# A change to a kernel

A Trainium2 kernel in raw Bass. Each change is traced through the code before it is run; then its result is given, and at the end why.

## The inputs

From the reference program:

~~~python
D_MODEL = 1024
BATCH = 1
SEQ = 1024
DEPTH = 1
ML_H = 4
ML_HD = D_MODEL // 8
ML_W = ML_H * ML_HD
ML_CONV = 4
ML_CHUNK = 64
ATT_H = 8
ATT_KV = 2
ATT_HD = 64
ATT_W = ATT_H * ATT_HD
WINDOW = 128
ATT_BLOCK = WINDOW
ROPE_THETA = 10000.0
MIX_W = ML_W + ATT_W
IN_COLS = 4 * ML_W + 2 * ML_H + ATT_W + 2 * ATT_KV * ATT_HD
D_FF = 2816
FFN_CONV = 3
N_MOD = 6
RMS_EPS = 1e-6
HEAD_DIM = 64
N_Q_HEADS = 8
N_KV_HEADS = 2
Q_PER_KV = N_Q_HEADS // N_KV_HEADS
ATTN_WIDTH = N_Q_HEADS * HEAD_DIM
KV_WIDTH = N_KV_HEADS * HEAD_DIM
ROPE_PAIRS = HEAD_DIM // 4
Q_BLOCK = 128
POOL_WINDOWS = (2, 4, 8, 16)
N_POOL_GROUPS = len(POOL_WINDOWS)
POOL_WIDTH = D_MODEL - ATTN_WIDTH
POOL_GROUP_DIM = POOL_WIDTH // N_POOL_GROUPS
MIX_WIDTH = ATTN_WIDTH + POOL_WIDTH
IN_WIDTH = ATTN_WIDTH + 2 * KV_WIDTH + POOL_WIDTH
D_FF_2 = ((8 * D_MODEL // 3 + 255) // 256) * 256
GRID_W = 64
EPS = 1e-6
_drawn_inputs = setup_inputs
def setup_inputs(seed=0):
    out = dict(first_inputs(seed))
    for name, value in second_inputs(seed + 1).items():
        if name != "x":
            out[name + "_2"] = value
    return out
def setup_inputs(seed=0):
    import zlib
    import numpy as np
    out = dict(_drawn_inputs(seed))
    spreads = {}
    factors = {'pre_mix_g': 3.751,
     'ml_conv_b': 8.0,
     'ml_i_b': 200.0,
     'ml_norm_g': 7.46,
     'attn_sinks': 8.0,
     'attn_norm_g': 4.042,
     'post_mix_g': 3.787,
     'pre_ffn_g': 2.773,
     'ffn_conv_b': 6.994,
     'post_ffn_g': 3.962,
     'norm1_g_2': 2.774,
     'q_norm_g_2': 8.0,
     'k_norm_g_2': 8.0,
     'pool_b_2': 6.442,
     'pool_scale_2': 3.127,
     'norm2_g_2': 7.709}
    for name, (base, spread) in spreads.items():
        noise = np.random.default_rng([zlib.crc32(name.encode()), seed]).standard_normal(out[name].shape)
        drawn = base * np.exp(spread * noise) if base else spread * noise
        out[name] = __import__('jax').numpy.asarray(drawn.astype(out[name].dtype))
    for name, factor in factors.items():
        out[name] = (out[name] * factor).astype(out[name].dtype)
    return out
~~~

## The kernel

This version passes the check below. Parts that the changes do not touch are left out, as marked.

~~~python
import math
from contextlib import ExitStack
import concourse.bass as bass
from concourse import mybir
F32 = mybir.dt.float32
F32R = mybir.dt.float32r
ALU = mybir.AluOpType
ACT = mybir.ActivationFunctionType
AX = mybir.AxisListType
P = 128
D = 1024
T = 1024
DK = D // P
NB = T // P
HALF = 512
FF = 2816
FT = FF // P
ML_H = 4
# ... lines 19 to 22 left out
SC = 0.125
# ... lines 24 to 47 left out
class At:
    def __init__(self, off, i=None, per=0):
        self.off, self.i, self.per = off, i, per
    def __add__(self, k):
        return At(self.off + k, self.i, self.per)
    def val(self, mul=1, add=0):
        return self.off * mul + add if self.i is None else self.i * (self.per * mul) + (self.off * mul + add)
    def half(self, mul=1, add=0):
        return At(self.off // 2, self.i, self.per // 2).val(mul, add)
# ... lines 57 to 73 left out
    def wait(self, back=0):
# ... lines 75 to 79 left out
def block_kernel(nc, a, out):
    ctx = ExitStack()
    with ctx:
# ... lines 83 to 108 left out
        with nc.sbuf_tensor("selF", [P, ML_H, P], F32) as select_rows, nc.sbuf_tensor("bandR", [P, 2, 2 * P], F32R) as bandR, \
             nc.sbuf_tensor("gateR", [P, 2, DK, 64], F32R) as gateR, nc.sbuf_tensor("gateF", [P, DK, 64], F32) as gateF:
# ... lines 111 to 126 left out
        cbuf = sb("cbuf", [P, 4, T])
# ... lines 128 to 145 left out
        ps = [ctx.enter_context(nc.psum_tensor(f"ps{i}", [P, T], F32)) for i in range(4)]
        up, down = ps[0:2], ps[2:4]
# ... lines 148 to 291 left out
        band = gateF[:, :, :].rearrange("p a b -> p (a b)").rearrange("p (b k) -> p b k", b=2)
        csil, sinks, qg, kg = small[:, 0:8], small[:, 8:16], small[:, 16:17], small[:, 17:18]
# ... lines 294 to 321 left out
        class Norm:
# ... lines 323 to 342 left out
            def act(self, act):
# ... lines 344 to 353 left out
                for k in range(DK):
                    act.wait_ge(self.scaled, last * DK + k + 1)
                    if self.shift is None:
                        ins = nc.scalar.activation(hhi[:, k, :], cbuf[:, k % 2, :], ACT.Copy)
                    else:
                        ins = nc.scalar.activation(hhi[:, k, :], cbuf[:, k % 2, :], ACT.Identity, bias=self.shift(k))
# ... lines 360 to 369 left out
            def dve(self, dve):
# ... lines 371 to 385 left out
                for k in range(DK + 1):
# ... lines 387 to 392 left out
                    if k >= 1:
                        j = k - 1
                        dve.wait_ge(self.op_hi, j + 1)
                        if self.shift is None:
                            ins = nc.vector.tensor_tensor(hlo[:, j, :], cbuf[:, j % 2, :],
                                                          hhi[:, j, :].bitcast(F32), ALU.subtract)
                        else:
                            ins = nc.vector.scalar_tensor_tensor(
# ... lines 401 to 558 left out
        class HalfNorm:
# ... lines 560 to 651 left out
            def dve_operands(self, dve, h, ks):
                tok, n0 = half(h), h * DK
                for k in ks:
# ... lines 655 to 662 left out
                    if k >= 1:
                        j = k - 1
                        dve.wait_ge(self.op_hi, n0 + j + 1)
                        if self.shift is None or self.shifted:
                            ins = nc.vector.tensor_tensor(hlo[:, j, tok], self.operand(j, tok),
                                                          hhi[:, j, tok].bitcast(F32), ALU.subtract)
                        else:
                            ins = nc.vector.scalar_tensor_tensor(
# ... lines 671 to 673 left out
            def act_operands(self, act, h, ks):
                tok = half(h)
                for k in ks:
# ... lines 677 to 681 left out
                    if self.shift is None or self.shifted:
                        ins = nc.scalar.activation(hhi[:, k, tok], self.operand(k, tok), ACT.Copy)
                    else:
                        ins = nc.scalar.activation(hhi[:, k, tok], self.operand(k, tok), ACT.Identity, bias=self.shift(k))
# ... lines 686 to 777 left out
        def exponentials(act, c):
            act.wait_ge(masked, c + 1)
            for h in range(ML_H):
                ins = nc.scalar.activation(row_bc[:, h, tok(c)], row_bc[:, h, tok(c)], ACT.Exp, bias=cols[:, 0, c, h:h + 1])
# ... lines 782 to 850 left out
        def in_act(act):
# ... lines 852 to 856 left out
            for t in range(N_IN):
# ... lines 858 to 880 left out
                elif kind == "conv":
# ... lines 882 to 886 left out
                    nc.scalar.activation(c, acc, ACT.Identity, scale=conv_w(t - 6, 3),
                                         bias=par_col("ml_conv_b", t - 6)).then_inc(tap, 1)
# ... lines 889 to 1008 left out
        def in_pool(pool):
# ... lines 1010 to 1015 left out
            def query(n):
                t = n + 2
                c, hi = cbuf[:, t % 4, :], query_hi_of[n % 2]
                pool.wait_ge(query_hi, n + 1)
                nc.gpsimd.tensor_tensor(c.bitcast(F32R), c, hi.bitcast(F32), ALU.subtract).then_inc(query_lo, 1)
# ... lines 1021 to 1031 left out
            for t in range(14, 18):
                pool.wait_ge(up_free, t + 3)
                pool.dma_start(spill[:, t - 14, :], cbuf[:, t % 4, :]).then_inc(spilled[t % 4], 16)
# ... lines 1035 to 1044 left out
        weights_, key_tok, scaled = ([work(ML_H, P) for _ in range(2)] for _ in range(3))
# ... lines 1046 to 1064 left out
        qa = ar(16, 4, T)
        ka, va = ar(32, T), ar(36, T)
# ... lines 1067 to 1069 left out
        c_turned, c_tokens, c_weights, c_values, c_gain = (
            sem("chunk_" + x) for x in ("turned", "tokens", "weights", "values", "gains"))
        c_main, c_update, c_out = (sem("chunk_" + x) for x in ("outputs", "update", "out_turned"))
        c_state, c_zero, c_last, c_den, c_sq, c_log, c_rstd, c_scaled, c_done, c_gained = (
            sem("chunk_" + x) for x in ("state", "ones", "last_head", "den", "squares", "logs", "rstd", "scaled",
                                        "done", "gained"))
        def chunk_sp(sp, first_query):
            for i in (2, 3):
                sp.wait_ge(spilled[i], 48)
                sp.dma_start(cbuf[:, i, :], spill[:, i + 2, :]).then_inc(kv_in[i - 2], 16)
# ... lines 1080 to 1131 left out
        def chunk_act(act, keys):
            def tokens(c):
                act.wait_ge(c_turned, c + 1)
                if c >= 2:
                    act.wait_ge(c_update, c - 1)
                    act.wait_ge(c_main, c - 1)
                if c < NB - 1:
                    nc.scalar.activation(key_tok[c % 2], ps_k, ACT.Copy)
                nc.scalar.activation(value_tok[c % 2][:, :, 0:P], ps_v, ACT.Copy).then_inc(c_tokens, 1)
            def squares_of(c):
                act.wait_ge(c_den, 5 * c + 5)
                act.wait_ge(c_weights, c + 1)
                for h in range(ML_H):
                    src = main_of(c, h)[:, 0:P] if h < 3 else last_head[c % 2][:, 0:P]
                    ins = nc.scalar.activation(row_bc[:, h, tok(c)], src, ACT.Square,
                                               scale=stats[c % 2][0][:, h:h + 1], accum_out=stats[c % 2][1][:, h:h + 1])
                ins.then_inc(c_sq, 1)
            def rstd(c):
                v = stats[c % 2][1]
                act.wait_ge(c_sq, c + 1)
                nc.scalar.activation(v, v, ACT.Ln, bias=eps, scale=1.0 / P).then_inc(c_log, 1)
                act.wait_ge(c_log, c + 1)
                nc.scalar.activation(v, v, ACT.Exp, scale=-0.5).then_inc(c_rstd, 1)
# ... lines 1155 to 1164 left out
        def chunk_pe(pe, keys):
# ... lines 1166 to 1186 left out
            def outputs(c):
                pe.wait_ge(c_weights, c + 1)
                pe.wait_ge(c_tokens, c + 1)
                pe.wait_ge(c_zero, 1)
                if c:
                    pe.wait_ge(c_gained, c)
                    pe.wait_ge(c_state, c)
                    pe.wait_ge(c_last, c)
                if c >= 2:
                    pe.wait_ge(c_scaled, c - 1)
                for h in range(ML_H):
                    mm = nc.tensor.matmul(main_of(c, h), weights_[c % 2][:, h, :], value_tok[c % 2][:, h, :],
                                          start=True, stop=(c == 0))
                    if c:
                        mm = nc.tensor.matmul(main_of(c, h), gained[c % 2][:, h, :], state[c % 2][:, h, :],
                                              start=False, stop=True)
                mm.then_inc(c_main, 1)
# ... lines 1204 to 1229 left out
        def chunk_dve(dve, keys):
# ... lines 1231 to 1239 left out
            def new_state(c):
                old, new = state[c % 2], state[(c + 1) % 2]
                dve.wait_ge(c_update, c + 1)
                if c == 0:
                    nc.vector.tensor_copy(new[:, 0:3, :], ps_update)
                    ins = nc.vector.tensor_copy(new[:, 3, :], ps_last_update)
                else:
                    dve.wait_ge(c_state, c)
                    for h in range(ML_H):
                        ins = nc.vector.scalar_tensor_tensor(out=new[:, h, :], in0=old[:, h, :],
                                                             scalar=decay[:, h, c:c + 1], in1=update_of(h),
                                                             op0=ALU.mult, op1=ALU.add)
                ins.then_inc(c_state, 1)
# ... lines 1253 to 1264 left out
            def scale(c):
# ... lines 1266 to 1305 left out
        def attention(name, full, stage, ka, va, mix=None, following=None):
            pad = 0 if full else P
            nkc = NB if full else 2
            wk = nkc * P
            ptile = ML_H * P
            vblocks = NB + pad // P
            kn = T + pad
            k0 = 0 if full else T
            o = k0 + 4 * kn
            khh = lflat[:, k0:k0 + 2 * kn].rearrange("p (g t) -> p g t", g=2)
            klo = lflat[:, k0 + 2 * kn:o].rearrange("p (g t) -> p g t", g=2)
# ... lines 1317 to 1319 left out
            if full:
                hidf = [v[:, :, :].rearrange("p k t -> p (k t)") for v in (hidhi, hidlo)]
                pths = [v.rearrange("p (k x) -> p k x", x=ptile) for v in (hflat[:, 0:4096], hidf[0])]
                ptls = [v.rearrange("p (k x) -> p k x", x=ptile) for v in (hflat[:, 4096:8192], hidf[1])]
                vband = None
            else:
# ... lines 1326 to 1345 stand in the diff
                def turned(self):
                    return down[0][:, :].rearrange("p (c g d) -> p c g d", g=2, d=64)
                def act_values(self, act):
                    act.wait_ge(S["vturned"], 1)
                    nc.scalar.activation(vall[:, pad // P:, :, 64:128], self.turned(), ACT.Copy).then_inc(S["vhi"], 1)
                def pool_zeros(self, pool):
                    nc.gpsimd.memset(klo[64:128, :, :].bitcast(F32), 0.0).then_inc(S["zeros"], 1)
                    pool.wait_ge(S["zeros"], 1)
                def pool_key(self, pool, g):
                    pool.wait_ge(S["keys"], 2 * g + 2)
                    nc.gpsimd.tensor_tensor(klo[0:64, g, pad:kn], ka[64 * g:64 * g + 64, :],
                                            khh[64 * g:64 * g + 64, g, pad:kn].bitcast(F32), ALU.subtract).then_inc(S["klo"], 1)
                    pool.wait_ge(S["klo"], g + 1)
                def dve_pads(self, dve):
                    nc.vector.memset(klo[0:64, :, 0:P].bitcast(F32), 0.0)
                    nc.vector.memset(khh[:, :, 0:P].bitcast(F32), 0.0)
# ... lines 1362 to 1369 stand in the diff
                                            vall[:, pad // P:, :, 64:128].bitcast(F32), ALU.subtract).then_inc(S["vlo"], 1)
                def pe(self, pe):
                    for c in range(NB):
                        mm = nc.tensor.transpose(down[0][:, c * P:(c + 1) * P], va[:, c * P:(c + 1) * P], identF[:, :])
                    mm.then_inc(S["vturned"], 1)
            lead = stage(Keys())
            ps_t = down[0]
            ps_o = [down[1][:, 0:512], down[1][:, 512:1024] if full else down[1][:, 0:512]]
# ... lines 1378 to 1387 left out
            def mixing(n, at):
                return not full and n.i is None and n.off == at
            def norm(n, e):
                return (n, e) if e < per_n else (n + 1, e - per_n)
            def unit(n, e):
                return At(n.off * per_n + e, n.i, n.per * per_n)
            def group(n, e):
                return At(n.off * 2 + e // units, n.i, n.per * 2)
            def ge(eng, s, at, add=0):
                if at.off + add > 0:
                    eng.wait_ge(s, at.val(add=add))
            def tokens(n):
                return bass.ds(n.val(P), P)
# ... lines 1401 to 1409 left out
            def gr_before(n, e):
                if e > 0:
                    return group(n, e - 1) if closes(e - 1) else None
                return None if n.off == 0 and n.i is None else group(n, 0) + (-1)
            def group_under(n, e):
                if not full:
                    return gr_before(n, e)
                if e < units and n.off == 0 and n.i is None:
                    return None
                return group(n, e) + (-1)
            def gr_closed(n, e):
                if not full:
                    return gr_before(n, e)
                return group_under(n, e) if closes(e) else None
            def side(gr):
                return (gr.off % 2) if full else 0
            parts = 4 if full else 1
            first_block = At(0)
            with nc.Block(name) as block:
                def gpsimd_program(pool):
                    def band(n):
# ... lines 1431 to 1436 stand in the diff
                            pool.wait_ge(S["vlo"], 1)
                            band(At(0))
                            mix.pool_high(pool, 0)
                    def body(n, more):
                        for e in range(per_n):
                            u, sl = unit(n, e), e % 2
                            pool.wait_ge(S["recip"], u.val(add=1))
                            q = 1 if full else 4
                            p = prob[sl].rearrange("p (r k) -> p r k", k=T // q)
                            nc.gpsimd.tensor_tensor(p, p, st[:, sl, 16:16 + q].unsqueeze(2).to_broadcast([P, q, T // q]),
                                                    ALU.mult).then_inc(S["scaled"], 1)
                            if mixing(n, 0):
                                mix.pool_high(pool, 1 + e)
                            if mixing(n, 5) and e == 0:
                                pool.wait_ge(S["out"], NB)
                            if mixing(n, 5) or mixing(n, 6):
                                mix.pool_square(pool, 2 * (n.off - 5) + e)
                            if mixing(n, 6) and e == 0:
# ... lines 1455 to 1466 stand in the diff
                    block.gpsimd(gpsimd_program)
                q_in = [[sem(f"{name}_queries{j}_{b}") for b in range(2)] for j in range(parts)]
                @block.sync
                def _(sp):
                    def fetch(n):
                        q = qsts[n.off % 2].rearrange("p j s t -> p (j s t)").bitcast(F32)
                        w = 1024 // parts
                        src = q_parts[:, bass.ds(n.val(), 1), :, :, :].rearrange("p n j s t -> p (n j s t)")
                        ge(sp, S["scores"], unit(n, 0), -per_n)
                        if n.off == 1:
                            sp.wait_ge(S["scores"], 1)
                        for j in range(parts):
                            if full and n.off == 0 and n.i is None:
# ... lines 1480 to 1491 left out
                @block.scalar
                def _(act):
                    def exponentials(n, e):
                        n, e = norm(n, e)
                        u, sl = unit(n, e), e % 2
# ... lines 1497 to 1503 stand in the diff
                                nc.scalar.activation(prob[sl][:, r * wk:(r + 1) * wk], up[sl][:, r * wk:(r + 1) * wk],
                                                     ACT.Exp, scale=SC, bias=st[:, sl, 4 + r:5 + r],
                                                     accum_out=st[:, sl, 8 + r:9 + r])
                            act.wait_ge(S["sink_arg"], u.val(add=1))
                            nc.scalar.activation(st[:, sl, 12:16], st[:, sl, 12:16], ACT.Exp).then_inc(S["exp"], 1)
# ... lines 1509 to 1511 left out
                    def body(n, more):
                        for e in range(per_n):
                            if full and n.off == 0 and n.i is None:
                                lead.act_unit(act, e)
                            if e + 1 < per_n or more:
                                exponentials(n, e + 1)
                            u, gr = unit(n, e), group(n, e)
                            if mixing(n, 7) and e == 1:
                                mix.act_first_root(act)
                            if e % units == 0:
                                ge(act, S["pv"], gr, -1)
                            for h in range(2):
                                act.wait_ge(S["turned"], u.val(2, h + 1))
                                nc.scalar.activation(half_of(pths[(e // units) % 2], e, h), half_src(h),
                                                     ACT.Copy).then_inc(S["p_hi"], 1)
                            gr = gr_closed(n, e)
                            if gr is not None and full:
                                copy_out(gr)
                            elif gr is not None:
                                take_out(n if e else n + (-1), gr, ((e - 1) // units) % 2)
                        if not more and full:
                            mix.act_early(act)
                            copy_out(group(n, per_n - 1))
                        elif not more:
                            take_out(n, group(n, per_n - 1), 1)
                    def take_out(n, gr, g):
                        act.wait_ge(S["pv"], gr.val(add=1))
                        for half in range(2):
                            o_ = ps_o[side(gr)][0:64, :].rearrange("p (j s t) -> p j s t", s=2, t=P)[:, :, half, :]
                            ins = nc.scalar.activation(qa[64 * half:64 * half + 64, 2 * g:2 * g + 2, tokens(n)], o_,
                                                       ACT.Copy)
                        ins.then_inc(S["out"], 1)
# ... lines 1544 to 1550 stand in the diff
                if not full:
                    block.gpsimd(gpsimd_program)
                @block.tensor
                def _(pe):
                    def scores(n, e, first=False):
                        n, e = norm(n, e)
# ... lines 1557 to 1559 left out
                        ge(pe, S["exp"], u, -1)
                        acc, q = up[e % 2], qsts[n.off % 2]
                        if full:
                            g, h = e // 4, e
                            for hf in range(2):
                                ks = slice(hf * HALF, (hf + 1) * HALF)
                                nc.tensor.matmul(acc[:, ks], q[:, h // 2, h % 2, :], khh[:, g, ks], start=True, stop=False)
                                mm = nc.tensor.matmul(acc[:, ks], q[:, h // 2, h % 2, :], klo[:, g, ks], start=False,
                                                      stop=True)
                        else:
                            mask = 0 if n.off == 0 and n.i is None else 1
                            keys = bass.ds(n.val(P), 2 * P)
                            for pr in range(2):
# ... lines 1573 to 1575 left out
                                for r in (2 * pr, 2 * pr + 1):
                                    h = 4 * e + r
                                    o_ = acc[:, r * wk:(r + 1) * wk]
# ... lines 1579 to 1582 left out
                        mm.then_inc(S["scores"], 1)
                    def turn(n, e):
                        u, sl = unit(n, e), e % 2
                        pe.wait_ge(S["scaled"], u.val(add=1))
# ... lines 1587 to 1594 left out
                    def values(gr, g, last, keys=range(nkc)):
                        if keys[0] == 0:
                            pe.wait_ge(S["p_lo"], last.val(2, 2))
                            ge(pe, S["out"], gr, -1 if full else 0)
                        if not full:
                            pe.wait_ge(S["band"], gr.half(1, 1))
                        o_ = ps_o[side(gr)]
# ... lines 1602 to 1617 left out
                    def ahead():
                        lead.pe(pe)
                        pe.wait_ge(S["zeros"], 1)
                        pe.wait_ge(S["klo"], 1)
                        scores(At(0), 0)
                        lead.pe_second(pe)
                        if not full:
                            pe.wait_ge(S["klo"], 2)
# ... lines 1626 to 1628 left out
                        pe.wait_ge(S["vlo"], 1)
                    def body(n, more):
                        for e in range(per_n):
                            if full and n.off == 0 and n.i is None:
                                if e == 2:
                                    pe.wait_ge(S["klo"], 2)
# ... lines 1635 to 1638 left out
                            if mixing(n, 7) and e == 1:
                                pe.wait_ge(S["sink_arg"], 2 * NB)
                                mix.pe_first_sum(pe)
                                pe.wait_ge(S["exp"], 2 * NB)
                                mix.pe_tile(pe, 0)
                            turn(n, e)
                            if full and n.off == 0 and n.i is None:
                                lead.pe_unit(pe, e)
                            if group_under(n, e) is not None:
                                if full:
                                    part = e % units
                                    values(group_under(n, e), 1 - e // units, unit(n, e) + (-1),
                                           range(2 * part, 2 * part + 2))
                                else:
                                    values(gr_before(n, e), ((e - 1) // units) % 2, unit(n, e) + (-1))
                        if not more and not full:
                            mix.pe_tile(pe, 1)
                        if not more:
                            values(group(n, per_n - 1), 1, unit(n, per_n - 1))
# ... lines 1658 to 1660 left out
                @block.vector
                def _(dve):
                    def maxima(n, e):
                        n, e = norm(n, e)
                        u, sl = unit(n, e), e % 2
# ... lines 1666 to 1677 stand in the diff
                            nc.vector.tensor_tensor(sk, ng, sink_pos[:, 4 * e:4 * e + 4], ALU.add)\
                              .then_inc(S["sink_arg"], 1)
                    def reciprocals(n, e):
                        u, sl = unit(n, e), e % 2
                        q = 1 if full else 4
                        su, sk, rc = (st[:, sl, 4 * i:4 * i + q] for i in (2, 3, 4))
                        dve.wait_ge(S["exp"], u.val(add=1))
                        if not full:
                            nc.vector.tensor_tensor(su, su, sk, ALU.add).then_inc(S["sum"], 1)
                            dve.wait_ge(S["sum"], u.val(add=1))
                        nc.vector.reciprocal(rc, su).then_inc(S["recip"], 1)
                    def split_probs(n, e):
                        u = unit(n, e)
                        i = (e // units) % 2
                        for h in range(2):
                            dve.wait_ge(S["p_hi"], u.val(2, h + 1))
# ... lines 1694 to 1707 stand in the diff
                            nc.vector.tensor_copy(sink_neg, sinks)
                            nc.vector.tensor_copy(sink_pos, sinks_in).then_inc(S["sinks"], 1)
                            dve.wait_ge(S["sinks"], 1)
                        maxima(At(0), 0)
                        lead.dve_second(dve)
# ... lines 1713 to 1718 left out
                    def body(n, more):
                        for e in range(per_n):
                            if full and n.off == 0 and n.i is None:
                                lead.dve_unit(dve, e)
                            if e + 1 < per_n or more:
                                reciprocals(*norm(n, e + 1))
                            if e + 2 < per_n or more:
                                maxima(n, e + 2)
                            split_probs(n, e)
                            if mixing(n, 0) and e == 1:
                                mix.low(dve, 0)
# ... lines 1730 to 1741 stand in the diff
        lasting = ("weights_loaded0", "weights_loaded1", "weights_hi", "weights_lo", "tiles_multiplied", "up_free",
                   "dve_step", "spilled0", "spilled1", "spilled2", "spilled3", "gate_rows_stored", "gain_rows_stored",
                   "query_hi_stored0", "query_hi_stored1")
        used_up = [n for n in sems if n not in lasting]
        class FirstLead:
            def __init__(self, keys):
                self.keys = keys
# ... lines 1749 to 1751 left out
            def act(self, act):
                in_act(act)
                chunk_act(act, self.keys)
                self.keys.act_values(act)
# ... lines 1756 to 1758 left out
            def pool(self, pool):
                in_pool(pool)
                chunk_pool(pool, self.keys)
# ... lines 1762 to 1774 left out
        class Mix:
# ... lines 1776 to 1832 left out
            def act_root(self, act, h):
                r = self.root(h)
                act.wait_ge(self.summed, h + 1)
                nc.scalar.activation(r, self.sums(h), ACT.Ln, bias=eps, scale=1.0 / 512).then_inc(self.log_done, 1)
                act.wait_ge(self.log_done, h + 1)
                nc.scalar.activation(r, r, ACT.Exp, scale=-0.5).then_inc(self.rstd_done, 1)
            def act_first_root(self, act):
                self.act_root(act, 0)
            def act(self, act):
                def hi(h, j):
                    act.wait_ge(self.product, 4 * h + j - 3)
                    nc.scalar.activation(hhi[:, j, half(h)], qa[:, j - 4, half(h)], ACT.Copy).then_inc(self.op_hi, 1)
                nc.scalar.activation(hhi[:, 3, :], self.tile(3), ACT.Copy).then_inc(self.op_hi, 1)
                for j in range(4):
                    nc.scalar.activation(self.square_of(1, j), qa[:, j, half(1)], ACT.Square).then_inc(self.squared, 1)
# ... lines 1848 to 1910 left out
        class OutFirst(OutProjection):
# ... lines 1912 to 1915 left out
            def act(self, act):
                norm, base = self.norm, self.base
                self.lead.act(act)
                for t in range(4):
# ... lines 1920 to 1922 left out
                    self.take(act, t, 0, up[t % 2]).then_inc(up_free, 1)
# ... lines 1924 to 1986 left out
        class SplitFeedForward:
# ... lines 1988 to 2184 left out
            def pe_pair(self, pe, j):
                F, n = self.F, j - 2
                for e in range(7) if n else self.FIRST:
# ... lines 2188 to 2211 left out
                    o, hi, lo = self.bank(j, z), self.wh(e), self.wl(e)
# ... lines 2213 to 2222 left out
            def pe_unit(self, pe, u):
                F, (i, q) = self.F, divmod(u, self.Q)
                side = up if i in (0, 1, 3, 5) else down
# ... lines 2226 to 2238 left out
            def unit_row(self, u, n, side, fresh=False):
                hi, lo = self.wh(self.down_slot(u)), self.wl(self.down_slot(u))
# ... lines 2241 to 2311 left out
            def act_ended(self, act, i):
                if i not in (0, 2):
                    return
                for n in range(4):
                    act.wait_ge(self.F["mm2"], self.ended(i, n))
                    o, side = (self.row(n, 0), up) if i == 0 else (self.row(4 + n, 1), down)
# ... lines 2318 to 2561 left out
        class ConvFeedForward(SplitFeedForward):
# ... lines 2563 to 2668 left out
            def act_taps(self, act, p):
                act.wait_ge(self.norm.scaled, 2 * DK)
                for t in range(2):
                    multiplied(act, At(self.base + 2 * p + t))
                    src, c = self.classical(p, t)
                    nc.scalar.activation(c, src, ACT.Identity, scale=self.col("ffn_conv_w2", p, FT * t),
                                         bias=self.col("ffn_conv_b", p, FT * t)).then_inc(self.F["tap0"], 1)
# ... lines 2676 to 2679 left out
            def act_tap(self, act, j, what, src):
                off = FT if what[0] == "v" else 0
                nc.scalar.activation(self.conv_out(j, what), src, ACT.Identity, scale=self.col("ffn_conv_w2", j, off),
                                     bias=self.col("ffn_conv_b", j, off)).then_inc(self.F["tap"], 1)
# ... lines 2684 to 2826 left out
            def dve_conv(self, dve, j, what):
# ... lines 2828 to 2832 left out
                for back, off in ((1, 2 * FT), (2, 0)):
# ... lines 2834 to 2837 left out
                    ins = nc.vector.scalar_tensor_tensor(out=o, in0=x, scalar=self.col("ffn_conv_w01", j, off + t * FT), in1=o,
# ... lines 2839 to 3011 left out
        class Pooling:
# ... lines 3013 to 3077 left out
            def act(self, act, g):
                act.wait_ge(self.product_done, self.order(g))
                nc.scalar.activation(pool_u[:, g, :], self.bank(g)[:, :], ACT.Identity, bias=coef[:, 32 + g:33 + g],
                                     scale=par_col("pool_scale_2", g)).then_inc(self.biased, 1)
# ... lines 3082 to 3091 left out
        class SecondInput:
# ... lines 3093 to 3131 left out
            def pe(self, pe):
                ffn1.pe(pe)
                pe.wait_ge(ffn1.F["band"], 32)
# ... lines 3135 to 3161 left out
            def root(self, act, n):
                act.wait_ge(summed, n + 1)
                nc.scalar.activation(head_root, head_root, ACT.Ln, bias=eps, scale=1.0 / 64).then_inc(logs, 1)
                act.wait_ge(logs, n + 1)
                nc.scalar.activation(head_root, head_root, ACT.Exp, scale=-0.5).then_inc(roots, 1)
            def query_hi(self, act, j):
# ... lines 3168 to 3171 left out
                nc.scalar.activation(self.hi_part(j).bitcast(F32R), self.row_of(5 + j), ACT.Copy).then_inc(q_hi, 1)
            def act(self, act):
                ffn1.act(act)
                act.wait_ge(norm1_2.parked, 32)
                for t in range(N_IN2):
# ... lines 3177 to 3192 left out
                    if t in POOLED2:
# ... lines 3194 to 3200 left out
                        nc.scalar.activation(pool_u[:, g, :], acc, ACT.Copy).then_inc(up_free, 1)
                        act.wait_ge(up_free, in2_base + t + 3)
                        act.sem_inc(pooling.given, 1)
                    else:
                        nc.scalar.activation(self.row_of(t), acc, ACT.Copy).then_inc(up_free, 1)
                    if t in ROPED2:
                        n = ROPED2.index(t)
                        act.wait_ge(up_free, in2_base + t + 3)
                        nc.scalar.activation(cbuf[:, 2 + n % 2, :], self.row_of(t), ACT.Square).then_inc(squared, 1)
# ... lines 3210 to 3279 left out
        class Operands:
# ... lines 3281 to 3285 left out
            def hi(self, act, j):
# ... lines 3287 to 3290 left out
                nc.scalar.activation(hhi[:, j, :], self.tile(j), ACT.Copy).then_inc(self.op_hi, 1)
# ... lines 3292 to 3341 left out
        class OutSecond(OutProjection):
# ... lines 3343 to 3408 left out
                add(6, 1).then_inc(up_free, 1)
                split(2)
                add(7, 1).then_inc(up_free, 1)
                split(3)
                norm.dve_operands(dve, 1, range(DK + 1))
            def pool(self, pool):
# ... lines 3415 to 3421 stand in the diff
        x_again = sem("x_again")
        norm2_2 = SecondNorm("norm2_2", xt, lambda k: par_col("norm2_g_2", k), None, 4, keep=kept)
        operands2 = Operands()
        out2 = OutSecond("w_out_2", T_OUT2, operands2, norm2_2, x_again)
        out2.first_added = sem("w_out_2_first_added")
        rows = chunk_work[:, :].rearrange("p (b d) -> p b d", d=D)
        out_v = out[0].rearrange("(b p) d -> b p d", p=P)
        class Output:
# ... lines 3430 to 3434 left out
            def late_bank(self, b):
                return up[b % 2][:, half(b // 2 % 2)]
# ... lines 3437 to 3465 left out
            def act(self, act):
                for i, b in enumerate(self.EARLY):
                    act.wait_ge(self.turned, i + 1)
                    nc.scalar.activation(rows[:, b, :], up[b % 2][:, :], ACT.Copy).then_inc(self.copied, 1)
                for i, b in enumerate(self.LATE):
                    act.wait_ge(self.right, i + 1)
                    nc.scalar.activation(rows[:, b, half(1)], self.late_bank(b), ACT.Copy).then_inc(self.right_copied, 1)
                for i, b in enumerate(self.LATE):
                    if i % 2 == 0:
                        act.wait_ge(self.left, i + 1)
                        nc.scalar.activation(rows[:, b, 0:384], self.late_bank(b)[:, 0:384], ACT.Copy).then_inc(self.act_left, 1)
                act.wait_ge(self.left, 4 + 3)
                nc.scalar.activation(self.last_rows(0), self.last_bank(0), ACT.Copy).then_inc(self.act_left, 1)
# ... lines 3479 to 3508 left out
    one = _np.tile(ang1, (4, 1))
# ... lines 3510 to 3512 left out
    two = _np.tile(_np.concatenate([row, row, col, col]), (2, 1))
# ... lines 3514 to 3534 left out
~~~

## The check

Each version is built for the chip and then run in the instruction-level simulator with its race detector on. The run must end, and the outputs must be finite and agree with the reference within bounds. A version can fail by a data race, a semaphore race, a deadlock, NaN or inf, wrong values, a read of memory that it has not written, or a refusal by the build. The simulator fills memory that was never written with NaN and refuses most reads of bytes that still belong to an earlier tile.

## Change 1, to the kernel above

~~~diff
--- before.py
+++ after.py
@@ -1326,20 +1326,20 @@
                 pths, ptls = [[hhi[:, 3 + 2 * i + j, :].rearrange("p (k x) -> p k x", x=ptile)
                                for i in range(2)] for j in range(2)]
                 vband = [hhi[:, 7, half(i)] for i in range(2)]
-            otmp = cbuf[:, 2, 0:512]
+            otmp, osum = cbuf[:, 2, 0:512], cbuf[:, 2, 512:1024]
             prob = [cbuf[:, 0, :], cbuf[:, 1, :]]
             st = sb(name + "_stats", [P, 2, 24])
             units = 4 if full else 1
             per_n = 2 * units
-            names = ["keys", "klo", "zeros", "vturned", "vhi", "vlo", "scores", "stat", "neg_max", "exp", "recip", "scaled",
+            names = ["keys", "klo", "zeros", "vturned", "vhi", "vlo", "scores", "neg_max", "exp", "recip", "scaled",
                      "turned", "p_hi", "p_lo", "pv", "out"]
-            names += ["out_copy"] if full else ["sum", "band", "sinks", "sink_arg"]
+            names += ["out_copy"] if full else ["stat", "sum", "band", "sinks", "sink_arg"]
             S = {x: sem(f"{name}_{x}") for x in names}
             sink_neg, sink_pos = down[1][:, HALF:HALF + 8], down[1][:, HALF + 8:HALF + 16]
             class Keys:
                 def act_key(self, act, g, r):
                     nc.scalar.activation(khh[64 * r:64 * r + 64, g, pad:kn], ka[64 * g:64 * g + 64, :],
-                                         ACT.Copy).then_inc(S["keys"], 1)
+                                         ACT.Copy, scale=SC if full else 1.0).then_inc(S["keys"], 1)
                 def act_keys(self, act, g):
                     self.act_key(act, g, 0)
                     self.act_key(act, g, 1)
@@ -1362,8 +1362,13 @@
                     nc.vector.memset(vall[:, 0, :, :].bitcast(F32), 0.0)
                 def dve_keys(self, dve, g):
                     dve.wait_ge(S["keys"], 2 * g + 2)
-                    nc.vector.tensor_tensor(klo[0:64, g, pad:kn], ka[64 * g:64 * g + 64, :],
-                                            khh[64 * g:64 * g + 64, g, pad:kn].bitcast(F32), ALU.subtract).then_inc(S["klo"], 1)
+                    k_, hi = ka[64 * g:64 * g + 64, :], khh[64 * g:64 * g + 64, g, pad:kn].bitcast(F32)
+                    if full:
+                        ins = nc.vector.scalar_tensor_tensor(out=klo[0:64, g, pad:kn], in0=k_, scalar=SC, in1=hi,
+                                                             op0=ALU.mult, op1=ALU.subtract)
+                    else:
+                        ins = nc.vector.tensor_tensor(klo[0:64, g, pad:kn], k_, hi, ALU.subtract)
+                    ins.then_inc(S["klo"], 1)
                 def dve_values(self, dve):
                     dve.wait_ge(S["vhi"], 1)
                     nc.vector.tensor_tensor(vall[:, pad // P:, :, 0:64], self.turned(),
@@ -1431,6 +1436,14 @@
                         ge(pool, S["pv"], At(2 * n.off, n.i, 2 * n.per), -2)
                         nc.gpsimd.tensor_copy(vband[n.off % 2],
                                               lflat[:, bass.ds(n.val(256, o), 512)]).then_inc(S["band"], 1)
+                    def outputs(n, gr, g):
+                        pool.wait_ge(S["out_copy"], gr.val(add=1))
+                        for half in range(2):
+                            o_, t_ = (v[0:64, :].rearrange("p (j s t) -> p j s t", s=2, t=P)[:, :, half, :] for v in (osum, otmp))
+                            ins = nc.gpsimd.tensor_tensor(qa[64 * half:64 * half + 64, 2 * g:2 * g + 2, tokens(n)],
+                                                          o_, t_, ALU.add)
+                        ins.then_inc(S["out"], 1)
+                        pool.wait_ge(S["out"], gr.val(add=1))
                     def ahead():
                         lead.pool(pool)
                         if not full:
@@ -1455,12 +1468,16 @@
                                 mix.pool_add(pool, 0)
                             if mixing(n, 7) and e == 0:
                                 mix.pool_add(pool, 1)
+                            gr = gr_closed(n, e)
+                            if gr is not None and full:
+                                outputs(n if e >= units else n + (-1), gr, 1 - e // units)
                         if not full and more:
                             band(n + 1)
                         if not full and not more:
                             clear(pool, used_up)
                     query_blocks(pool, ahead, body)
                     if full:
+                        outputs(At(NB - 1), group(At(NB - 1), per_n - 1), 1)
                         lead.pool_last(pool)
                         following.pool(pool)
                 if full:
@@ -1497,7 +1514,7 @@
                         act.wait_ge(S["neg_max"], u.val(add=1))
                         ge(act, S["turned"], At(2 * u.off, u.i, 2 * u.per), -2)
                         if full:
-                            nc.scalar.activation(prob[sl], up[sl][:, :], ACT.Exp, scale=SC, bias=st[:, sl, 4:5],
+                            nc.scalar.activation(prob[sl], up[sl][:, :], ACT.Exp, bias=st[:, sl, 4:5],
                                                  accum_out=st[:, sl, 8:9]).then_inc(S["exp"], 1)
                         else:
                             for r in range(4):
@@ -1544,7 +1561,8 @@
                     def copy_out(gr):
                         act.wait_ge(S["pv"], gr.val(add=1))
                         ge(act, S["out"], gr)
-                        nc.scalar.activation(otmp[0:64, :], ps_o[side(gr)][64:128, :], ACT.Copy).then_inc(S["out_copy"], 1)
+                        nc.scalar.activation(otmp[0:64, :], ps_o[side(gr)][64:128, :], ACT.Copy)
+                        nc.scalar.activation(osum[0:64, :], ps_o[side(gr)][0:64, :], ACT.Copy).then_inc(S["out_copy"], 1)
                     query_blocks(act, ahead, body)
                     if full:
                         following.act(act)
@@ -1666,12 +1684,13 @@
                         q = 1 if full else 4
                         mx, ng, sk = (st[:, sl, 4 * i:4 * i + q] for i in (0, 1, 3))
                         dve.wait_ge(S["scores"], u.val(add=1))
-                        nc.vector.tensor_reduce(mx, up[sl].rearrange("p (r k) -> p r k", k=wk), AX.X, ALU.max)\
-                          .then_inc(S["stat"], 1)
-                        dve.wait_ge(S["stat"], u.val(add=1))
                         if full:
-                            nc.vector.tensor_scalar(ng, mx, -SC, None, ALU.mult).then_inc(S["neg_max"], 1)
+                            nc.vector.tensor_reduce(ng, up[sl].rearrange("p (r k) -> p r k", k=wk), AX.X, ALU.max,
+                                                    negate=True).then_inc(S["neg_max"], 1)
                         else:
+                            nc.vector.tensor_reduce(mx, up[sl].rearrange("p (r k) -> p r k", k=wk), AX.X, ALU.max)\
+                              .then_inc(S["stat"], 1)
+                            dve.wait_ge(S["stat"], u.val(add=1))
                             nc.vector.scalar_tensor_tensor(out=ng, in0=mx, scalar=-SC, in1=sink_neg[:, 4 * e:4 * e + 4],
                                                            op0=ALU.mult, op1=ALU.min).then_inc(S["neg_max"], 1)
                             dve.wait_ge(S["neg_max"], u.val(add=1))
@@ -1694,14 +1713,6 @@
                             nc.vector.tensor_tensor(half_of(ptls[i], e, h), half_src(h),
                                                     half_of(pths[i], e, h).bitcast(F32), ALU.subtract)\
                               .then_inc(S["p_lo"], 1)
-                    def outputs(n, gr, g):
-                        dve.wait_ge(S["out_copy"], gr.val(add=1))
-                        for half in range(2):
-                            o_ = ps_o[side(gr)][0:64, :].rearrange("p (j s t) -> p j s t", s=2, t=P)[:, :, half, :]
-                            t_ = otmp[0:64, :].rearrange("p (j s t) -> p j s t", s=2, t=P)[:, :, half, :]
-                            ins = nc.vector.tensor_tensor(qa[64 * half:64 * half + 64, 2 * g:2 * g + 2, tokens(n)],
-                                                          o_, t_, ALU.add)
-                        ins.then_inc(S["out"], 1)
                     def ahead():
                         lead.dve(dve)
                         if not full:
@@ -1730,12 +1741,8 @@
                             if mixing(n, 7) and e == 0:
                                 mix.low(dve, 1)
                                 mix.low(dve, 2)
-                            gr = gr_closed(n, e)
-                            if gr is not None and full:
-                                outputs(n if e >= units else n + (-1), gr, 1 - e // units)
                         if not more and full:
                             mix.dve_early(dve)
-                            outputs(n, group(n, per_n - 1), 1)
                     query_blocks(dve, ahead, body)
                     if full:
                         following.dve(dve)
@@ -3415,7 +3422,7 @@
                 self.norm.add_squares(pool, 0, 0, range(1, 7))
                 self.norm.add_squares(pool, 0, 1, range(4, 7))
         retired = retire("attn_")
-        for x in ("keys", "klo", "zeros", "vturned", "vhi", "vlo", "scores", "stat", "neg_max", "exp", "recip", "scaled",
+        for x in ("keys", "klo", "zeros", "vturned", "vhi", "vlo", "scores", "neg_max", "exp", "recip", "scaled",
                   "turned", "p_hi", "p_lo", "pv", "out", "out_copy", "queries0_0", "queries0_1", "queries1_0", "queries1_1", "queries2_0", "queries2_1", "queries3_0", "queries3_1"):
             sem("attn2_" + x)
         retired_later = retire("norm_ffn_") + retire("mix_") + retire("ffn1_")
~~~

### Trace

1. The hunks, in order.
- 1326: adds `osum = cbuf[:, 2, 512:1024]`; `stat` leaves the semaphore list when `full`.
- `act_key`: the Copy into `khh` gains `scale=SC` when `full`.
- 1362 `dve_keys`: when `full`, `klo = ka*SC - khh` by `scalar_tensor_tensor`.
- 1431: `outputs` appears on GpSimd, reads `osum`, `otmp`, writes `qa`, waits `out_copy`, increments and waits `out`.
- 1455: GpSimd `body` calls `outputs` for closed groups; the last group follows `query_blocks`, ahead of `lead.pool_last`.
- 1497: the full Exp loses `scale=SC`.
- 1544 `copy_out`: a second Copy, `ps_o[side(gr)][0:64]` into `osum`, now carries `out_copy`.
- 1666 `maxima`: full path is one `tensor_reduce` with `negate=True` into `ng`.
- 1694, 1730: VectorE `outputs` and its calls are removed, with the wait on `out_copy`.
- 3415: `attn2_stat` is no longer declared.

2. Scale on the keys. Scores are `q·khh + q·klo`. Both parts must carry SC once the Exp drops it. `act_key` writes `khh = round(SC*ka)`; `dve_keys` writes `SC*ka - khh`. SC is 0.125, a power of two, so the split is as exact as before. `ng = -max(scores)` equals the old `-SC*max`, and Exp computes `exp(score + ng)`. Does any other writer fill `klo` unscaled? `pool_key` is unchanged: `ka - khh`. If the full stage called it, `klo` would hold `0.875*ka` and the scores would be wrong. No caller of it is printed. The printed `chunk_pool(pool, self.keys)` hands `keys` to GpSimd code in the first (windowed) stage, where the scale stays 1.0. The printed lines show no call in the full stage.

3. Operands of the new `scalar_tensor_tensor`: `in0` starts at partition `64*g`, `in1` at `64*g`; both 0 for g=0, both 64 for g=1. The Trainium skill (VectorE: DVE Perf Modes) says the back end refuses this instruction when SBUF inputs start on different partitions; these match, and the scalar is an immediate. Legal.

4. `stat`. For `full` its only printed uses, the increment and the wait, move into the `else` branch, and both name lists drop it. `mx` is unread in the full path. `ng` (`st[:, sl, 4:5]`) is now written directly after `dve.wait_ge(S["scores"], u+1)`. Is the Exp of unit u-2, which reads the same slot as bias, finished? `scores` for u is preceded by `ge(pe, S["exp"], u, -1)`: exp ≥ u-1, so unit u-2 is done. For u=5: exp ≥ 4, units 0..3 finished, slot 1 free.

5. GpSimd operands. `osum[0:64]` and `otmp[0:64]` are SBUF, fp32, both from partition 0; no PSUM operand remains. Each view is [64, 2, 128], matching `qa[64*half:+64, 2g:2g+2, tokens(n)]`. For half=1 the output starts at partition 64 while inputs start at 0. `pool_key` with g=1 has the mirror form, inputs at 64 and output at 0. The Trainium skill does not say whether GpSimd may shift partitions between input and output, so this point stays open as a build risk, with no printed line that refuses it.

6. `osum` writers and readers. ScalarE writes `osum[0:64]` in `copy_out(gr)`; GpSimd reads it after `out_copy ≥ gr+1`. The increment sits on the `osum` Copy, the last of the pair, behind the `otmp` Copy on the same strict FIFO queue. Overwrite: `ge(act, S["out"], gr)` waits out ≥ gr, i.e. GpSimd has finished group gr-1. Group 0: no wait; group 7: out ≥ 7; group 15: out ≥ 15. The increment is on the half=1 instruction; both halves read the same partitions 0..63, and the Trainium skill (TensorE: Matmul & The Clock Gate) gives GpSimd as strict FIFO per Q7 core. Earlier users of `cbuf[:, 2, :]` include `cbuf[:, 2 + n % 2, :]` squares in `SecondInput.act`, written on ScalarE over all 1024 columns; their readers are left out. They covered `otmp` equally, and the first `copy_out` stands behind pv ≥ 1.

7. Group indices on GpSimd, `per_n = 8`, `units = 4`, `closes` taken as true at e=3 and 7 (its body is left out). n=0: e=3 gives None; e=7 gives group 1-1=0, `outputs(0, 0, g=0)`. n=3: e=3 gives 5, tokens of block 2, g=1; e=7 gives 6, block 3, g=0. n=7: 13, 14, then the tail call `group(At(7), 7)` = 14+1 = 15, g=1. Sixteen increments of `out`, the same arguments as the removed VectorE calls.

8. PSUM banks. `ps_o` sides are the two 2 KiB banks of `down[1]`. ScalarE reads side(gr) after pv ≥ gr+1. TensorE reuses that side for gr+2 after `ge(pe, S["out"], gr, -1)` where `ge` emits a wait: out ≥ gr+1, which follows `out_copy ≥ gr+1`, which follows both Copies; for groups 5 and 9 `ge` emits none (off + add is 0), and the wait on `scaled` in `turn`, behind the earlier `outputs` on GpSimd, orders them. VectorE no longer touches the bank.

9. Cycle? Group G = group(n,e)-1 closes at unit u=(n,3). TensorE: `turn(u)` needs scaled(u), issued by GpSimd before `outputs(G)`; the last `values` part then gives pv(G). ScalarE: exp(u+1), p_hi(u), then `copy_out(G)`, needing pv(G) and out ≥ G, which GpSimd gave four units earlier. GpSimd completes `outputs(G)`, then scaled(u+1) needs recip(u+1), from exp(u+1), already issued. TensorE's next group G+1 needs out ≥ G only. For n=3, e=3: G=5, pv ≥ 6, out ≥ 5, then out=6. The tail: `copy_out(15)` needs pv ≥ 16 and out ≥ 15, neither behind the tail call. No cycle forms, and every waited value comes from one engine counting in order.

10. Removed VectorE waits. `following.dve` once stood behind `out_copy ≥ 16` and behind the VectorE writes of `qa`. It now does not. `mix.act_early` and `mix.dve_early` precede the last group and may read `qa` tiles of g=0; on entry to `mix.act_early` ScalarE holds out ≥ 14, the same count as before, since `out` means the same thing. What `Operands` and `OutSecond` wait on in VectorE is left out. On GpSimd, `pool.wait_ge(S["out"], gr+1)` orders every `qa` write before `lead.pool_last` and `following.pool`.

11. Weighing. No printed line gives a fault. The arithmetic is unchanged by a power-of-two move, counts match, banks are ordered. Open points, in order of meeting: the partition-shifted GpSimd write at build, an unscaled `pool_key` call, and a VectorE reader of `qa` after the block; each rests on unseen lines. The riskiest new access is the ScalarE write of `osum` against the GpSimd read of the previous group, closed by `ge(act, S["out"], gr)`. The version should pass.

Verdict before the run: it passes the check (chance of passing: 62 in 100).

### Result

The version passed the check. It also gave the right result on a Trainium2 chip.

## Why change 1 passed

A near version failed with a data race:

~~~text
RaceCondition: Serialization hazard (Pool instruction with Q7 core 0 writing SBUF partitions 64-79 then Pool instruction with Q7 core 4 writing SBUF partitions 64-79): the earlier instruction is Pool instruction #336 and engine Pool is only synchronized with Pool instructions through #334 when the current instruction issues; two Q7 cores both reading, or both writing, the same 16 SBUF partitions at the same time can corrupt data and hang the Pool engine (seen on trn2 hardware). Make the Pool engine wait for the earlier instruction's completion before it issues the current one.
Earlier instruction:
[cut]
~~~

From that version to this one:

~~~diff
--- before.py
+++ after.py
@@ -1444,4 +1444,5 @@
                                                           o_, t_, ALU.add)
                         ins.then_inc(S["out"], 1)
+                        pool.wait_ge(S["out"], gr.val(add=1))
                     def ahead():
                         lead.pool(pool)
~~~

The tightest place is the GpSimd `outputs`. For `half` = 1 it writes `qa[64:128]`. By the message, cores are counted from the operand's start partition, so core 0 writes partitions 64-79. The next GpSimd instruction in `body` is the in-place `tensor_tensor(p, p, ...)` on `prob[sl]`, which starts at partition 0, so core 4 writes partitions 64-79. It is likely the later instruction of the pair; the message is cut and does not name it.

The rule comes from the message: two Q7 cores must not write the same 16 partitions at once, even at different bytes. The Trainium skill (GPSIMD Engine Reference) agrees that consecutive Pool instructions are no barrier between cores. `S["recip"]` comes from VectorE and says nothing about the `qa` write.

`pool.wait_ge(S["out"], gr.val(add=1))` closes it: the increment sits on the `half` = 1 add, so GpSimd holds until that add is complete. The near version lacks only this line, and was synchronized only through #334, short of the earlier instruction #336. The two halves need no wait between them: both read from partition 0, and they write 0-63 and 64-127.

The kernel before the change ran this add on VectorE, outside the hazard. The rest holds because `khh` and `klo` both carry `SC`, and `ge(act, S["out"], gr)` guards `osum`. The near version on a chip: not run.

The trace in hindsight. The pass was reached without the deciding reason. Step 10 quoted `pool.wait_ge(S["out"], gr+1)` only as ordering `qa` before `lead.pool_last` and `following.pool`, and missed the two-core hazard on partitions 64-79 inside the loop. Steps 2 to 9 recount correctly: sixteen groups, out ≥ gr, out ≥ gr+1. Step 11 ranked the `osum` overwrite riskiest; the near version shows the shifted `qa` write to be the tight place. Steps 2, 6, 7 and 10 rested on left-out lines (whether `pool_key` is called, earlier `cbuf[:, 2, :]` readers, `closes`, `following.dve`). The result settles the open doubts: the build accepts the partition-shifted GpSimd write, values are right on the chip, and the detector found no unordered VectorE reader of `qa`.

To carry over. When an instruction moves to GpSimd with an operand that starts at a partition other than 0, map cores to partitions for it and for its GpSimd neighbours. Where two different cores would both write, or both read, the same 16 partitions, check for a wait on the earlier instruction's completion, even if the tensors differ.
